# A change to a kernel

A Trainium2 kernel in raw Bass. Each change is traced through the code before it is run; then its result is given, and at the end why.

## The inputs

From the reference program:

~~~python
D_MODEL = 2048
BATCH = 1
SEQ = 256
DEPTH = 1
MIX_WIDTH = D_MODEL
CONV_WIDTH = MIX_WIDTH // 2
CONV_GROUPS = 8
CONV_K = 3
ATTN_WIDTH = MIX_WIDTH - CONV_WIDTH
N_DIFF_HEADS = 8
DIFF_DK = ATTN_WIDTH // N_DIFF_HEADS // 2
DIFF_DV = 2 * DIFF_DK
FFN_DIM = 5632
Q_BLOCK = 128
EPS = 1e-6
IN_COLS = 3 * CONV_WIDTH + 3 * ATTN_WIDTH
kernel_name = "hybrid_conv_diffattn_macaron_block"
_drawn_inputs = setup_inputs
def setup_inputs(seed: int = 0) -> dict:
    key = jax.random.key(seed)
    ks = jax.random.split(key, 20)
    f32 = jnp.float32
    def w(k, shape, fan_in):
        return jax.random.normal(k, shape, f32) * fan_in ** -0.5
    def gain(k, shape):
        return 1.0 + 0.05 * jax.random.normal(k, shape, f32)
    return {
        "x": jax.random.normal(ks[0], (BATCH, SEQ, D_MODEL), f32),
        "ffn1_norm": gain(ks[1], (DEPTH, D_MODEL)),
        "ffn1_w_gate": w(ks[2], (DEPTH, D_MODEL, FFN_DIM), D_MODEL),
        "ffn1_w_up": w(ks[3], (DEPTH, D_MODEL, FFN_DIM), D_MODEL),
        "ffn1_w_down": w(ks[4], (DEPTH, FFN_DIM, D_MODEL), FFN_DIM),
        "mix_norm": gain(ks[5], (DEPTH, D_MODEL)),
        "w_in": w(ks[6], (DEPTH, D_MODEL, IN_COLS), D_MODEL),
        "conv_w": w(ks[7], (DEPTH, CONV_K, CONV_WIDTH), CONV_K),
        "lambda_q1": 0.1 * jax.random.normal(ks[8], (DEPTH, DIFF_DK), f32),
        "lambda_k1": 0.1 * jax.random.normal(ks[9], (DEPTH, DIFF_DK), f32),
        "lambda_q2": 0.1 * jax.random.normal(ks[10], (DEPTH, DIFF_DK), f32),
        "lambda_k2": 0.1 * jax.random.normal(ks[11], (DEPTH, DIFF_DK), f32),
        "subln_w": gain(ks[12], (DEPTH, DIFF_DV)),
        "w_out": w(ks[13], (DEPTH, MIX_WIDTH, D_MODEL), MIX_WIDTH),
        "ffn2_norm": gain(ks[14], (DEPTH, D_MODEL)),
        "ffn2_w_gate": w(ks[15], (DEPTH, D_MODEL, FFN_DIM), D_MODEL),
        "ffn2_w_up": w(ks[16], (DEPTH, D_MODEL, FFN_DIM), D_MODEL),
        "ffn2_w_down": w(ks[17], (DEPTH, FFN_DIM, D_MODEL), FFN_DIM),
        "final_norm": gain(ks[18], (D_MODEL,)),
    }
def setup_inputs(seed=0):
    import zlib
    import numpy as np
    out = dict(_drawn_inputs(seed))
    spreads = {}
    factors = {'lambda_k1': 8.0, 'lambda_q2': 8.0, 'subln_w': 2.925, 'ffn2_norm': 3.661}
    for name, (base, spread) in spreads.items():
        noise = np.random.default_rng([zlib.crc32(name.encode()), seed]).standard_normal(out[name].shape)
        drawn = base * np.exp(spread * noise) if base else spread * noise
        out[name] = __import__('jax').numpy.asarray(drawn.astype(out[name].dtype))
    for name, factor in factors.items():
        out[name] = (out[name] * factor).astype(out[name].dtype)
    return out
~~~

## The kernel

This version passes the check below. Parts that the changes do not touch are left out, as marked.

~~~python
import concourse.bass as bass
from concourse import mybir
from contextlib import ExitStack
F32 = mybir.dt.float32
F32R = mybir.dt.float32r
I32 = mybir.dt.int32
ALU = mybir.AluOpType
ACT = mybir.ActivationFunctionType
P = 128
QUADS = 4
MOVED = 16 * QUADS * QUADS
D = 2048
SEQ = 256
TT = SEQ // P
FFN = 5632
HEADS = 8
DV = 128
DK = 64
KD = D // P
KF = FFN // P
W = 512
KC = 2
RING = 4
CD = KD // KC
CF = KF // KC
GROUPS = FFN // W
XG = D // W
BT = W // P
HALF = 1024
J = HALF // W
HJ = W // DV
# ... lines 32 to 41 left out
PAIRED = {Q: K, V: B}
# ... lines 43 to 47 left out
G, U, P1, P2, P3, P4, P5, P6, P7 = "G", "U", "P1", "P2", "P3", "P4", "P5", "P6", "P7"
# ... lines 49 to 71 left out
def forms_of(ffn, c):
    n, m = problems(ffn, c), problems(ffn, c + 1)
    out = []
    rest = [(c, p, q) for p in (P2, P4) for q in range(n)]
    chain = [(c + 1, p, q) for p in CHAIN for q in range(m)]
    after = LAST_AFTER if c == FIRST else CHAIN_AFTER.get((n, m), ())
    late = [(c, p, 0) for p in LATE] if (ffn, c) in LATE_AFTER else []
    more = [(c, p, 0) for p in MORE] if (ffn, c) in MORE_AFTER else []
    for kind, extra, after in ((G, rest + late, REST_AFTER.get(n, ()) + LATE_AFTER.get((ffn, c), ())),
                               (U, chain + more, after + MORE_AFTER.get((ffn, c), ()))):
# ... lines 82 to 92 left out
def mix_unit(u):
    if u in PAIRED:
        return (0, P1, 1, P5, 2, P3, 3, P6, 4, P7, P2, P4, 5)
# ... lines 96 to 100 left out
def skipped_chunks(u):
    return CD - len([k for k in mix_unit(u) if k not in CHAIN + (P2, P4)])
# ... lines 103 to 110 left out
def out_unit(g):
    if g == OUT_PAIR:
        return (0, P1, 1, P5, 2, P3, 3, P6, 4, P7, P2, 5, P4)
    return tuple(range(CD - out_skipped(g)))
def out_skipped(g):
    return 2 if g in (OUT_PAIR, OUT_PAIR + 1) else 0
def out_last(g):
    return out_unit(g)[-1]
# ... lines 119 to 126 stand in the diff
CH_FFN2 = CH_OUT + len(OUT_FORMS)
CH_END = CH_FFN2 + FORMS[1]
BLOCK_FORMS = {ch + f for ffn, ch in enumerate((CH_FFN1, CH_FFN2)) for f in range(FORMS[ffn]) if FFN_ORDER[ffn][f][1] not in (G, U)}
BLOCK_FORMS |= {CH_MIX + f for f, (_, _, k) in enumerate(MIX_ORDER) if k in CHAIN + (P2, P4)}
BLOCK_FORMS |= {CH_OUT + f for f, (_, k) in enumerate(OUT_FORMS) if k in CHAIN + (P2, P4)}
FORM_OF_RAW = [f for f in range(CH_END) if f not in BLOCK_FORMS]
RAW_OF = {f: m for m, f in enumerate(FORM_OF_RAW)}
# ... lines 134 to 156 left out
PR_DOWN1 = PR_FFN1 + GROUPS
PR_MIX = PR_DOWN1 + XG // 2
PR_OUT = PR_MIX + 3 * J
PR_FFN2 = PR_OUT + XG // 2
PR_DOWN2 = PR_FFN2 + GROUPS
TURNED_XM = 2 * XG
TURNED_X2 = TURNED_XM + 2 + HEADS
TB_X1 = 0
TB_XM = TB_X1 + 2 * XG
TB_HEAD = TB_XM + 2 * XG
TB_X2 = TB_HEAD + HEADS
# ... lines 168 to 176 left out
def hybrid_block(nc, x_in, wg1, wu1, wd1, w_in, w_out, wg2, wu2, wd2, gf, columns, lambdas, out):
    ctx = ExitStack()
    with ctx:
# ... lines 180 to 252 left out
        turn_in = sb("turn_in", [P, TT, W])
# ... lines 254 to 315 left out
        bank = [ctx.enter_context(nc.psum_tensor(f"bank{i}", [P, W], F32)) for i in range(8)]
        T_LOW, T_HIGH = (4, 5), (6, 7)
# ... lines 318 to 342 left out
        x_stored = sem("x_stored")
# ... lines 344 to 348 left out
        drained = [sem("drained_first"), sem("drained_second")]
        turned = sem("turned")
        turned_hi = sem("turned_hi")
        turned_lo = sem("turned_lo")
        squares_ready = sem("squares_ready")
# ... lines 354 to 356 left out
        block_turned = sem("block_turned")
        block_moved = sem("block_moved")
# ... lines 359 to 363 left out
        x_saved = sem("x_saved")
# ... lines 365 to 395 left out
        def _(sp):
            def load(f, w, pair, col):
# ... lines 398 to 400 left out
                src = w[0].rearrange("(k p) n -> p k n", p=P)[:, KC * pair:KC * pair + KC, bass.ds(col, W)]
                sp.dma_start(raw[m % RING][:], src).then_inc(raw_loaded[m % RING], 16)
            def load_x(g, rows=x_in[0]):
                src = rows.rearrange("(t p) n -> p t n", p=P)[:, :, g * W:(g + 1) * W]
                sp.dma_start(x[:, :, g * W:(g + 1) * W], src).then_inc(x_loaded[g], 16)
            def load_block(to, loaded, src_of, pair):
                w, col = src_of
                src = w[0].rearrange("(k p) n -> p k n", p=P)[:, KC * pair:KC * pair + KC, col:col + W]
                sp.dma_start(to[:], src).then_inc(loaded, 16)
# ... lines 410 to 418 left out
            def feed_mix(j, u):
                for k in mix_unit(u):
# ... lines 421 to 428 left out
                    if u == K and k == 4:
                        sp.wait_ge(lo_ready, CH_MIX + MIX_AT[j, Q, P4] + 1)
# ... lines 431 to 433 left out
                    if u == X and j + 1 < J:
                        if k == 1:
                            sp.wait_ge(lo_ready, CH_MIX + MIX_AT[j, V, P4] + 1)
# ... lines 437 to 441 left out
            def feed(ch, ffn, wg, wu, wd):
# ... lines 443 to 446 left out
                def block_free(c, p, q):
                    if c == FIRST:
                        sp.wait_ge(lo_ready, ch + AT[ffn, c - 2, P4, 1] + 1)
                        sp.wait_ge(chunk_used, ch + AT[ffn, c - 2, P7, 1] + 1)
                    elif c == LAST:
                        sp.wait_ge(chunk_used, ch + AT[ffn, FIRST, G, 0])
                        if q == 0:
                            sp.wait_ge(lo_ready, ch + AT[ffn, FIRST, {P7: L7, P4: L4}[p], 0] + 1)
# ... lines 455 to 475 left out
                def load_late_b12(c):
                    if c == FIRST:
                        sp.wait_ge(chunk_used, ch + AT[ffn, FIRST, G, 0])
                    else:
                        sp.wait_ge(lo_ready, ch + AT[ffn, LAST, P4, 0] + 1)
                    load_block(first_late_b12, late_b12_loaded, ups(c), problem_chunks(c, problems(ffn, c))[0])
                def load_late_b22(c):
                    if c == FIRST:
                        sp.wait_ge(chunk_used, ch + AT[ffn, GROUPS - 1, P4, 0] + 1)
# ... lines 485 to 517 left out
                for c in range(ROUNDS):
# ... lines 519 to 547 left out
                    elif n == 1 and m == 2:
                        load_b12(c + 1, 0)
                        sp.wait_ge(squares_ready, XG)
                        sp.wait_ge(turned, 2 * XG)
# ... lines 552 to 577 left out
                        up(c, 3)
                        up(c, 4)
                        up(c, 5)
                    elif m:
                        up(c, 1)
                        load_b12(c + 1, 0)
                        if ffn:
                            sp.wait_ge(x_stored, 16 * XG)
                        else:
                            sp.wait_ge(squares_ready, XG)
                            sp.wait_ge(turned, 2 * XG)
                        load_b12(c + 1, 1)
                        up(c, 2)
                        load_b22(c + 1, 0)
                        load_b22(c + 1, 1)
                        up(c, 3)
# ... lines 594 to 599 left out
                    else:
                        for k in range(1, plain_chunks(ffn, c)):
# ... lines 602 to 611 left out
                            if ch == CH_FFN1 and c == LAST and k == 11:
                                sp.wait_ge(kept_added, 2)
                                sp.wait_ge(chunk_used, ch + AT[ffn, LAST, P4, 1] + 1)
# ... lines 615 to 619 left out
                    if c + 1 < ROUNDS:
                        last = plain_chunks(ffn, c + 1) - 1
                        for k in range(last):
# ... lines 623 to 638 left out
                            if c + 1 == FIRST and k == 7:
                                sp.wait_ge(lo_ready, ch + AT[ffn, FIRST, P4, 0] + 1)
# ... lines 641 to 651 left out
            def first_chunk(w):
                src = w[0].rearrange("(k p) n -> p k n", p=P)
# ... lines 654 to 656 left out
                sp.dma_start(raw[0][:, 0], src[:, 0, 0:W]).then_inc(half_loaded, 16)
                sp.dma_start(x[:, :, h:W], rows[:, :, h:W]).then_inc(x_loaded[0], 16)
                sp.dma_start(raw[0][:, 1], src[:, 1, 0:W]).then_inc(raw_loaded[0], 16)
# ... lines 660 to 689 left out
            for t in range(TT):
                for g in (1, 0, 3):
                    sp.wait_ge(scaled[g % 2], (t * XG + g) // 2 + 1)
                    cs = slice(g * W, (g + 1) * W)
                    sp.dma_start(out[0, t * P:(t + 1) * P, cs], x[:, t, cs]).then_inc(stored, 16)
            sp.wait_ge(stored, 16 * XG * TT)
        @block.tensor
        def _(pe):
# ... lines 698 to 739 left out
            def drained_before(second, pair):
                if pair > 0:
                    pe.wait_ge(drained[second], pair * TT)
            def mark_written(f, ffn, first):
                if ffn:
                    pe.wait_ge(squares_ready, 3 * XG)
# ... lines 746 to 849 left out
            def mix_product(j, u, p):
# ... lines 851 to 853 left out
                if p == P1:
                    pe.wait_ge(drained[1], (PR_MIX + 3 * j + u // 2) * TT)
# ... lines 856 to 859 left out
                if p == P3:
# ... lines 861 to 869 left out
                if p == P4:
                    product(f, 1, a_hi[1][1], a_lo[1][1])
            def first_unit():
                for kk in range(KC):
# ... lines 874 to 878 left out
                    if kk == 0:
                        pe.wait_ge(turned_lo, TB_X1 + 1)
# ... lines 881 to 886 left out
            def banks_free(pair, second):
                if not (isinstance(pair, int) and pair == 0):
                    pe.wait_ge(drained[second], pair * TT)
            def turn(src, banks, t, done):
                for b in range(2):
                    for kk in range(2):
                        blk = 2 * b + kk
                        mm = pe.transpose(bank[banks[b]][:, kk * SEQ + t * P:kk * SEQ + (t + 1) * P],
# ... lines 895 to 905 stand in the diff
                    pe.wait_ge(x_half if b == 0 else x_loaded[0], 16)
                for kk in range(2):
                    for t in range(TT):
                        mm = pe.transpose(bank[banks[b]][:, kk * SEQ + t * P:kk * SEQ + (t + 1) * P],
                                          x[:, t, g * W + (2 * b + kk) * P:g * W + (2 * b + kk + 1) * P], ident[:])
                mm.then_inc(turned, 1)
            def turn_x(g):
                if g >= 2:
                    pe.wait_ge(turned_lo, TB_X1 + 2 * (g - 1))
# ... lines 915 to 917 left out
            def feed_round(ch, pr, ffn, tbx, c, start=False, early=None):
                for g, kind, k in forms_of(ffn, c):
# ... lines 920 to 928 left out
                    second = kind == U
                    last = plain_chunks(ffn, c) - 1
                    if k == 0 and problems(ffn, c) and not second:
                        pe.wait_ge(snapped, snaps_before(ffn, c) + 4)
                    if k == 0 and not problems(ffn, c):
                        drained_before(second, pr + c - (c > 0))
# ... lines 935 to 942 left out
                    if c == 0 and kind == G:
                        pe.wait_ge(turned_lo, tbx + k + 1)
                    if ffn and c == LAST and second and k > last - RING + 1:
                        continue
                    if ffn and c == LAST and second and k == last - RING + 1:
                        for t in range(TT):
                            for kk in range(k, last + 1):
                                pe.wait_ge(lo_ready, ch + AT[ffn, c, kind, kk] + 1)
                                chunk(ch + AT[ffn, c, kind, kk], ffn, c, second, kk, opens=False, ends=(kk == last), tiles=(t,))
# ... lines 952 to 997 left out
            def scores(hb, h, j):
                if h == 0:
                    pe.wait_ge(part_moved, MOVED * (3 * j + 2))
# ... lines 1001 to 1004 left out
                for c in range(2):
                    cs = slice(c * DK, (c + 1) * DK)
# ... lines 1007 to 1016 left out
            def head_out(hb, h, pair):
                pe.wait_ge(attn_copied, hb + h + 1)
                if h == 0:
                    pe.wait_ge(drained[0], (pair + 2) * TT)
# ... lines 1021 to 1025 left out
            def turn_head(hb, tb, h):
                pe.wait_ge(heads_scaled, hb + h + 1)
                pe.wait_ge(turned_lo, tb + h)
                for t in range(TT):
                    mm = pe.transpose(bank[4][:, t * P:(t + 1) * P], head[:, t], ident[:])
                mm.then_inc(turned, 1)
# ... lines 1032 to 1039 left out
            def turn_gated(j):
                for t in range(TT):
                    pe.wait_ge(drained[1], (PR_MIX + 3 * j + 2) * TT + t + 1)
                    turn(part_s[C], (5, 6), t, conv_turned)
            for j, u, k in MIX_ORDER:
                pair, hb, tb = PR_MIX + 3 * j, HJ * j, TB_HEAD + HJ * j
                if k in CHAIN + (P2, P4):
# ... lines 1047 to 1050 left out
                elif k == 0:
                    banks_free(pair + u // 2, u % 2)
                if u == Q and k == 0:
                    pe.wait_ge(turned_lo, TB_XM + 2 * (XG - 1))
                if u == Q and skipped_chunks(u) + k >= CD - 2:
# ... lines 1056 to 1062 stand in the diff
                    s = CD * (u - B) + step
                    for h in range(HJ):
                        if s == 5 * h + 5:
                            head_out(hb, h, pair)
                        if s == 5 * h + 8:
                            turn_head(hb, tb, h)
# ... lines 1069 to 1072 left out
            def ready(k):
                if k in (0, 2, 3):
                    pe.wait_ge(turned_lo, TB_X2 - (HJ, 0, HJ // 2, 0)[k])
                if k == 4:
                    pe.wait_ge(conv_lo, 1)
                if k == 6:
# ... lines 1079 to 1085 stand in the diff
                m = RAW_OF[f]
                act.wait_ge(raw_loaded[m % RING], ring_count(m))
                if f >= RING:
                    act.wait_ge(chunk_used, f - RING + 1)
                act.activation(w_hi[f % RING][:], raw[m % RING][:], ACT.Copy).then_inc(hi_ready, 1)
            def high_product(f, ffn, c, p, q):
# ... lines 1092 to 1094 left out
                elif p == P3:
# ... lines 1096 to 1098 left out
                else:
                    act.wait_ge(summed[q], SUMS * n + {P5: 1, P6: 2, P7: 3, P4: 4}[p])
# ... lines 1101 to 1117 left out
            def high_mix(f):
                j, u, p = MIX_ORDER[f] if f < MIX_FORMS else (J, Q, f - MIX_FORMS)
                if p not in CHAIN + (P2, P4):
# ... lines 1121 to 1125 left out
                elif p == P3:
# ... lines 1127 to 1129 left out
                else:
                    act.wait_ge(summed[0], SUMS * n + {P5: 1, P6: 2, P7: 3, P4: 4}[p])
                act.wait_ge(chunk_used, CH_MIX + f - RING + 1)
                act.activation(w_hi[(CH_MIX + f) % RING][:], mix_form_in(p), ACT.Copy).then_inc(hi_ready, 1)
            def keep_part(j, u, p):
                second = PAIRED[u]
# ... lines 1136 to 1145 left out
            def split_x(tb, banks, gain, hi, k0, halves=range(2), whole=None):
                for b in halves:
                    act.wait_ge(turned, tb + b + 1)
# ... lines 1149 to 1159 left out
            def split_hidden(hid, c):
                act.wait_ge(hid_moved[hid // GROUPS], MOVED * (c + 1))
# ... lines 1162 to 1172 left out
            def scale_last(t):
                act.wait_ge(x_saved, 3 * XG + 1 + t)
                act.wait_ge(rstd_ready, 4 + t)
                for g in range(0, XG, 2):
                    cs = slice(g * W, (g + 1) * W)
                    act.activation(x[:, t, cs], x[:, t, cs], ACT.Copy, scale=rstd[:, t:t + 1]).then_inc(scaled[0], 1)
                act.wait_ge(scaled[0], (t + 1) * XG // 2)
                act.dma_start(out[0, t * P:(t + 1) * P, cs], x[:, t, cs]).then_inc(stored, 16)
            def squares(src, q, waits, junk, last=False):
                if not (isinstance(q, int) and q == 0):
                    act.wait_ge(sums_taken, q)
                for t in range(TT):
                    waits(t)
                    a = act.activation(junk[t], src[:, t], ACT.Square, accum_out=sq[:, t:t + 1])
                    if last:
                        a.then_inc(last_squares, 1)
                        act.wait_ge(last_squares, t + 1)
                        act.wait_ge(sums_scaled, 1)
                        act.activation(orstd[:, t:t + 1], sq[:, t:t + 1], ACT.Sqrt, bias=ssum[:, t:t + 1], scale=1.0 / D)\
                           .then_inc(last_roots, 1)
                        scale_last(t)
                if not last:
                    a.then_inc(squares_ready, 1)
            def unit_done(ch_end, pair, second, t):
                if t == 0:
                    act.wait_ge(upper_done, pair * 2 + second + 1)
                else:
                    act.wait_ge(chunk_used, ch_end)
            def feed_round(ch, pr, ffn, norm, c, start=False, early=None):
                n, m, nx = problems(ffn, c), problems(ffn, c + 1), c + 1
                q0, r = (XG, 3 * XG)[ffn], (0, 2 * XG)[ffn]
                def squared(g):
                    squares(turn_in, q0 + g, lambda t: act.wait_ge(drained[g % 2], (pr + GROUPS + g // 2) * TT + t + 1),
                            (bank[4][:], bank[5][:]), last=(ffn == 1 and g == XG - 1))
                def gated(t):
                    unit_done(ch + AT[ffn, c, G, plain_chunks(ffn, c) - 1] + 1, pr + c, 0, t)
                    act.activation(gate[:, t], bank[4 * (c % 2) + t][:], ACT.Silu, scale=rstd[:, t:t + 1]).then_inc(drained[0], 1)
                def free_before(second):
                    if pr + c > 0:
                        act.wait_ge(drained[second], (pr + c) * TT)
# ... lines 1213 to 1228 left out
                for i, (g, kind, k) in enumerate(ahead_of(ffn, c)):
# ... lines 1230 to 1246 left out
                    if c == 0:
                        if at == (1, P1, 0):
                            split_tokens(1, 0, token_use(ffn, 1, 0) + 1)
                        if at == (0, U, 2):
                            act.wait_ge(rstd_ready, norm)
                            if pr > 0:
                                act.wait_ge(drained[1], pr * TT)
# ... lines 1254 to 1368 left out
            def split_last(tb, r):
                act.wait_ge(gcol_ready, r + XG)
                split_x(tb, T_HIGH, gcol, xT_hi, BT * (XG - 1))
            def split_block(r, g):
                act.wait_ge(gcol_ready, r + g + 1)
                act.wait_ge(block_moved, MOVED * (r * (XG - 1) // XG + g + 1))
# ... lines 1375 to 1379 left out
            def high_out(f):
                p = OUT_FORMS[f][1] if f < len(OUT_FORMS) else None
                if p not in CHAIN + (P2, P4):
# ... lines 1383 to 1386 left out
                elif p == P3:
# ... lines 1388 to 1390 left out
                else:
                    act.wait_ge(summed[0], SUMS * OUT_GROUPS_BEFORE + {P5: 1, P6: 2, P7: 3, P4: 4}[p])
                act.wait_ge(chunk_used, CH_OUT + f - RING + 1)
                act.activation(w_hi[(CH_OUT + f) % RING][:], out_form_in(p), ACT.Copy).then_inc(hi_ready, 1)
            def project(pr, q, r, early):
                for f, (g, k) in enumerate(OUT_FORMS):
                    high_out(f + RING)
                    if g == 0:
                        early(k)
                    if (g, k) in OUT_BLOCK_AT:
                        split_block(r, OUT_BLOCK_AT[g, k])
# ... lines 1402 to 1408 stand in the diff
                    act.wait_ge(conv_turned, 2 * j + b + 1)
                    act.activation(upad[:, 2 * b:2 * b + 2, 2:SEQ + 2], bank[5 + b][:].rearrange("p (a n) -> p a n", a=2),
                                   ACT.Copy).then_inc(conv_copied, 1)
            def split_conv(j):
                act.wait_ge(conv_ready, j + 1)
# ... lines 1414 to 1432 left out
            for f, (j, u, k) in enumerate(MIX_ORDER):
                pair, hb, tb = PR_MIX + 3 * j, HJ * j, TB_HEAD + HJ * j
# ... lines 1435 to 1438 left out
                if u == C and k == CD - 1:
                    for t in range(TT):
                        unit_done(CH_MIX + MIX_AT[j, u, k] + 1, pair + u // 2, u % 2, t)
                        act.activation(part_s[u][:, t], bank[2 * (u % 2) + t][:], ACT.Copy,
                                       scale=rstd[:, t:t + 1]).then_inc(drained[u % 2], 1)
                for step in mix_steps(u, k) if k not in CHAIN + (P2, P4) else ():
                    s = CD * (u - B) + step
                    for h in range(HJ):
# ... lines 1447 to 1453 left out
                        if s == 5 * h + 8:
                            act.wait_ge(turned, TURNED_XM + 2 + hb + h + 1)
# ... lines 1456 to 1470 left out
                if u == V and k == 2:
                    act.wait_ge(part_moved, MOVED * (3 * j + 1))
# ... lines 1473 to 1486 left out
        def _(dve):
            steps = Steps(dve, vector_step)
            link = steps.link
            def low(f, src=None):
                dve.wait_ge(hi_ready, f + 1)
                if src is None:
                    src = raw[RAW_OF[f] % RING]
# ... lines 1494 to 1516 left out
            def mix_tokens(ch):
                dve.wait_ge(turned_lo, TB_XM + 2)
# ... lines 1519 to 1521 left out
            def out_tokens():
                tiles = slice(OUT_TILES, OUT_TILES + 2 * KC)
                dve.wait_ge(chunk_used, CH_MIX + MIX_AT[J - 1, V, P7] + 1)
                dve.wait_ge(turned_lo, TB_HEAD + HJ)
# ... lines 1526 to 1534 left out
            def token_blocks(c, q, ch, ffn):
                s = sums_of_tokens(c, q)[0]
                k = KC * problem_chunks(c, q)[0]
                if c < GROUPS:
                    dve.wait_ge(turned_lo, (TB_X1, TB_X2)[ffn] + 2 * XG)
                    if ffn == 0:
                        dve.sem_inc(token_sums[q], 1)
# ... lines 1542 to 1569 left out
            def split_x(tb, banks, gain, hi, lo, k0, halves=range(2), ready=False):
                for b in halves:
                    if not ready:
                        dve.wait_ge(turned_hi, tb + b + 1)
# ... lines 1574 to 1580 left out
                    v.then_inc(turned_lo, 1)
# ... lines 1582 to 1584 left out
            def turn_quads(src, done):
                for t in range(TT):
                    v = turn_half(src, t)
                v.then_inc(done, 1)
# ... lines 1589 to 1602 left out
            def add_squares(q):
                if not (isinstance(q, int) and q == 0):
                    dve.wait_ge(sums_taken, q)
                dve.wait_ge(squares_ready, q + 1)
                dve.tensor_tensor(ssum[:], ssum[:], sq[:], ALU.add).then_inc(sums_taken, 1)
            def norm_factor(groups_before):
                dve.wait_ge(sums_taken, groups_before)
                inverse_root(nv[:], ssum[:], rstd[:], D)
                dve.sem_inc(rstd_ready, 1)
                link(dve.memset(ssum[:], 0.0))
            def finish(t):
# ... lines 1614 to 1619 left out
                dve.sem_inc(rstd_ready, 1)
                dve.wait_ge(x_saved, 3 * XG + 1 + t)
                for g in range(1, XG, 2):
                    cs = slice(g * W, (g + 1) * W)
                    dve.tensor_scalar(x[:, t, cs], x[:, t, cs], rstd[:, ts], None, ALU.mult).then_inc(scaled[1], 1)
            def unit_done(ch_end, pair, second, t):
                if t == 0:
                    dve.wait_ge(upper_done, pair * 2 + second + 1)
                else:
                    dve.wait_ge(chunk_used, ch_end)
            def times_gate(ffn, pr, c):
                if problems(ffn, c - 1):
                    dve.wait_ge(drained[0], (pr + c) * TT)
                    dve.wait_ge(drained[1], (pr + c) * TT)
                    link(dve.tensor_tensor(turn_in[:], turn_in[:], gate[:], ALU.mult))
            def feed_round(ch, pr, ffn, c, start=False, early=None):
                n, m, nx, hid = problems(ffn, c), problems(ffn, c + 1), c + 1, GROUPS * ffn
                (b11, b12, b22), q0, r = blocks(nx), (XG, 3 * XG)[ffn], (0, 2 * XG)[ffn]
                def add_kept(g):
# ... lines 1639 to 1641 left out
                    cs = slice(g * W, (g + 1) * W)
                    dve.tensor_tensor(x[:, :, cs], x[:, :, cs], kept_down[:], ALU.add).then_inc(kept_added, 1)
                def settle(g):
                    b, second, end = GROUPS + g // 2, g % 2, ffn and g == XG - 1
                    dve.wait_ge(squares_ready, q0 + g)
                    dve.wait_ge(x_saved, r + g + 1)
                    dve.wait_ge(x_loaded[g], 48 if ffn else 32)
                    dve.wait_ge(late_added, LATE_SUMS * (late_before(ffn, b) + late_problems(ffn, b)))
                    if g % 2:
                        dve.wait_ge(kept_added, 2 * ffn + g // 2 + 1)
                    if g > 0 and not ffn:
                        dve.wait_ge(turned_lo, TB_XM + 2 * g)
                    if g == 0:
                        dve.wait_ge(hid_lo, hid + GROUPS)
                    if end:
                        dve.wait_ge(sums_taken, 4 * XG - 1)
                        dve.tensor_scalar(ssum[:], ssum[:], 1.0 / D, EPS, ALU.mult, ALU.add).then_inc(sums_scaled, 1)
                        dve.wait_ge(sums_scaled, 1)
                    for t in range(TT):
                        unit_done(ch + AT[ffn, b, U if second else G, plain_chunks(ffn, b) - 1] + 1, pr + b, second, t)
                        dve.scalar_tensor_tensor(out=turn_in[:, t], in0=bank[4 * (b % 2) + 2 * second + t][:], scalar=0.5,
                                                 in1=x[:, t, g * W:(g + 1) * W], op0=ALU.mult, op1=ALU.add)\
                           .then_inc(drained[second], 1)
                        if end:
                            finish(t)
                def turn_block(g):
                    dve.wait_ge(drained[g % 2], (pr + GROUPS + g // 2 + 1) * TT)
                    turn_quads(turn_in, block_turned)
# ... lines 1670 to 1687 left out
                def late_add(i, more=0):
# ... lines 1689 to 1691 left out
                    cs = slice(g * W, (g + 1) * W)
# ... lines 1693 to 2028 left out
            def split_last(tb):
                split_x(tb + 2 * (XG - 1), T_HIGH, gcol, xT_hi, xT_lo, BT * (XG - 1))
            def split_block(tb, g):
                for b in range(BT):
                    if b % 2 == 0:
                        dve.wait_ge(turned_hi, tb + 2 * g + b // 2 + 1)
                    for t in range(TT):
                        ts = slice(t * P, (t + 1) * P)
                        v = dve.scalar_tensor_tensor(
                            out=xT_lo[:, BT * g + b, ts].rearrange("p (q i) -> p q i", q=QUADS), in0=turned_in[:, :, b, t],
                            scalar=gcol[:, b:b + 1], op0=ALU.mult, op1=ALU.subtract,
                            in1=xT_hi[:, BT * g + b, ts].bitcast(F32).rearrange("p (q i) -> p q i", q=QUADS))
                    if b % 2:
                        v.then_inc(turned_lo, 1)
            def low_out(f):
# ... lines 2044 to 2046 left out
                low(CH_OUT + f, out_form_in(p) if p in CHAIN + (P2, P4) else None)
# ... lines 2048 to 2051 left out
                if p == P3:
# ... lines 2053 to 2064 left out
            def out_add(i):
                p, of, far, t = ((P1, 5, 0, 0), (P5, 4, 1, 1), (P6, 5, 1, 0), (P3, 4, 1, 0), (P7, 5, 0, 1), (P7, 5, 1, 1))[i]
                cs = slice((OUT_PAIR + far) * W, (OUT_PAIR + far + 1) * W)
                dve.wait_ge(x_saved, 1 + XG)
                dve.wait_ge(chunk_used, CH_OUT + OUT_AT[OUT_PAIR, p] + 1)
                if i in (3, 5):
                    dve.wait_ge(out_added, {3: 3, 5: 2}[i])
# ... lines 2072 to 2096 stand in the diff
                        if k == 4:
                            out_add(3)
                        if k == P7:
                            out_add(4)
                        if k == P2:
                            out_add(5)
                    low_out(f + RING)
                    if g == 0:
# ... lines 2105 to 2114 stand in the diff
                    dve.wait_ge(conv_copied, 2 * j + 2)
                for b in range(BT):
                    if tap == 0:
                        v = dve.tensor_scalar(conv[:, b], upad[:, b, 0:SEQ], cw[:, 0, b:b + 1], None, ALU.mult)
                    else:
                        v = dve.scalar_tensor_tensor(out=conv[:, b], in0=upad[:, b, tap:tap + SEQ], scalar=cw[:, tap, b:b + 1],
                                                     in1=conv[:, b], op0=ALU.mult, op1=ALU.add)
                link(v)
            def times_b(j):
                dve.wait_ge(part_moved, MOVED * (3 * j + 3))
                link(dve.tensor_tensor(by_quads(conv[:]), by_quads(conv[:]), by_rows(bT[:]), ALU.mult))
                dve.sem_inc(conv_ready, 1)
            def split_conv(j):
                dve.wait_ge(conv_hi, j + 1)
                dve.sem_inc(conv_free, 1)
# ... lines 2130 to 2139 left out
            def lambda_dots():
                dve.wait_ge(lam_loaded, 16)
                for n in range(2):
                    link(dve.tensor_tensor_reduce(lam_rows[:, 2 * n], lam_rows[:, 2 * n], lam_rows[:, 2 * n + 1], 1.0, 0.0,
                                                  ALU.mult, ALU.add, lam_dot[:, n:n + 1]))
                dve.sem_inc(lam_dots, 1)
                link(dve.tensor_scalar(sub_col[:], cols[:, COL_SUB:COL_SUB + 1], 1.0 - LAMBDA_INIT, None, ALU.mult))
# ... lines 2147 to 2149 left out
            dve.wait_ge(turned, 1)
            for k in range(2):
                v = dve.tensor_scalar(xT_hi[:, k], bank[T_LOW[0]][:, k * SEQ:(k + 1) * SEQ], cols[:, k:k + 1], None, ALU.mult)
            v.then_inc(half_turned, 1)
            dve.wait_ge(half_turned, 1)
            dve.sem_inc(turned_hi, 1)
# ... lines 2156 to 2169 left out
            for f, (j, u, k) in enumerate(MIX_ORDER):
                pair, hb, tb = PR_MIX + 3 * j, HJ * j, TB_HEAD + HJ * j
                if f + 1 == MIX_FORMS or MIX_ORDER[f + 1][1] != u:
                    if u == X:
                        dve.wait_ge(drained[0], (pair + 3) * TT)
                        for t in range(TT):
                            unit_done(CH_MIX + f + 1, pair + 2, 1, t)
                            dve.scalar_tensor_tensor(out=part_s[C][:, t], in0=bank[2 + t][:], scalar=rstd[:, t:t + 1],
                                                     in1=part_s[C][:, t], op0=ALU.mult, op1=ALU.mult)\
                               .then_inc(drained[1], 1)
                    elif u != C:
                        dve.wait_ge(snapped, mix_snaps_before(j, u) + 4)
                        for t in range(TT):
                            unit_done(CH_MIX + f + 1, pair + u // 2, u % 2, t)
                            dve.scalar_tensor_tensor(out=part_s[u][:, t], in0=bank[2 * (u % 2) + t][:], scalar=rstd[:, t:t + 1],
                                                     in1=part_s[u][:, t], op0=ALU.mult, op1=ALU.add)\
                               .then_inc(drained[u % 2], 1)
                for step in mix_steps(u, k) if k not in CHAIN + (P2, P4) else ():
                    s = CD * (u - B) + step
                    for h in range(HJ):
# ... lines 2190 to 2197 left out
                        if s == 5 * h + 8:
                            dve.wait_ge(turned_hi, tb + h + 1)
                            tile = bass.ds(j * HJ + (KD // 2 + h), 1)
                            dve.scalar_tensor_tensor(out=yT_lo[:, tile, :].rearrange("p a n -> p (a n)"),
                                                     in0=bank[4][:, 0:SEQ], scalar=sub_col[:, 0:1],
                                                     in1=yT_hi[:, tile, :].rearrange("p a n -> p (a n)").bitcast(F32),
                                                     op0=ALU.mult, op1=ALU.subtract).then_inc(turned_lo, 1)
                        if s == 5 * h + 1:
                            dve.wait_ge(scores_ready, n)
                            dve.memset(spare[:], 0.0)
                            for c in range(2):
                                for t in range(TT):
                                    cs = slice(t * P, t * P + (t + 1) * P)
# ... lines 2211 to 2213 left out
                            dve.tensor_scalar(negmax[:], rowmax[:], -SCALE, None, ALU.mult).then_inc(masked, 1)
                        if s == 5 * h + 2:
# ... lines 2216 to 2218 left out
                            for t in range(TT):
                                cs = slice(t * P, t * P + (t + 1) * P)
                                link(dve.tensor_scalar(attn[:, cs], probs[:, 0, cs], rinv[:, t:t + 1], None, ALU.mult))
                            for t in range(TT):
                                cs = slice(t * P, t * P + (t + 1) * P)
# ... lines 2224 to 2229 left out
                if u in (K, V, C) and k == 0:
                    n = (K, V, C).index(u)
                    dve.wait_ge(drained[(u - 1) % 2], (pair + (u - 1) // 2 + 1) * TT)
                    if 3 * j + n > 0:
                        dve.wait_ge(part_moved, MOVED * (3 * j + n))
                    turn_quads(part_s[u - 1], part_turned)
# ... lines 2236 to 2248 left out
            project(PR_OUT, 2 * XG, XG, last_conv)
            for c in range(ROUNDS):
                feed_round(CH_FFN2, PR_FFN2, 1, c, early=(lambda: split_last(TB_X2)) if c == 0 else None)
        @block.gpsimd
        def _(pool):
# ... lines 2254 to 2268 left out
            def keep_x(g):
                pool.wait_ge(x_saved, 1 + XG + g + 1)
                dst = x_kept.rearrange("(t p) n -> p t n", p=P)[:, :, g * W:(g + 1) * W]
                pool.dma_start(dst, x[:, :, g * W:(g + 1) * W]).then_inc(x_stored, 16)
            def save(pr, tb, gain, r):
                for g in range(XG):
                    n = (XG - 1) * r + g + 1
# ... lines 2276 to 2286 stand in the diff
            def move_hidden(f):
                for c in range(1, GROUPS + 1):
                    pool.wait_ge(hid_turned, f * GROUPS + c)
                    move(turned_in, hid_moved[f])
# ... lines 2291 to 2295 left out
            pool.sem_inc(x_saved, 1)
            move_hidden(0)
            save(PR_DOWN1, TB_XM, COL_GM, 0)
# ... lines 2299 to 2303 left out
            save(PR_OUT, TB_X2, COL_G2, 1)
            def gain(g, t):
                cs = slice(g * W, (g + 1) * W)
                pool.wait_ge(drained[g % 2], (PR_DOWN2 + g // 2) * TT + t + 1)
                gains = (gfin_left, gfin_right)[g // 2][:, (g % 2) * W:(g % 2 + 1) * W]
                return pool.tensor_tensor(x[:, t, cs], turn_in[:, t], gains, ALU.mult)
            move_hidden(1)
            pool.wait_ge(chunk_used, CH_FFN2 + AT[1, FIRST, G, 0])
            for to, cs in ((gfin_left, slice(0, D // 2)), (gfin_right, slice(D // 2, D))):
                pool.dma_start(to[:], gf.rearrange("(a n) -> a n", a=1)[:, cs].broadcast_to([P, D // 2])).then_inc(gfin_loaded, 16)
            pool.wait_ge(gfin_loaded, 32)
            for g in range(XG - 1):
                for t in range(TT):
                    p = gain(g, t)
                p.then_inc(x_saved, 1)
            for t in range(TT):
                gain(XG - 1, t).then_inc(x_saved, 1)
# ... lines 2321 to 2346 left out
~~~

## The check

Each version is built for the chip and then run in the instruction-level simulator with its race detector on. The run must end, and the outputs must be finite and agree with the reference within bounds. A version can fail by a data race, a semaphore race, a deadlock, NaN or inf, wrong values, a read of memory that it has not written, or a refusal by the build. The simulator fills memory that was never written with NaN and refuses most reads of bytes that still belong to an earlier tile. The race detector takes semaphore waits and drains, with what follows from them, as order. Queue order serves between TensorE's matmuls and transposes, except in the row-tile case below; on another engine it does not order a compute instruction's write after an earlier compute instruction's read, whatever the distance. It also counts as data races, when nothing orders them, two engines on one PSUM bank and 32-partition quadrant, reads included; two matmuls from different row tiles of one tiling mode into one bank and quadrant; and two Pool instructions in which different Q7 cores both read or both write the same 16 partitions, the cores being counted from each operand's start partition. A wait on an engine's compute instruction covers its earlier compute instructions. Most reads of SBUF or PSUM bytes last written under another tensor's name are refused, padding included.

## Change 1, to the kernel above

~~~diff
--- before.py
+++ after.py
@@ -119,8 +119,9 @@
 OUT_PAIR = 1
 OUT_FORMS = [(g, k) for g in range(XG) for k in out_unit(g)]
 OUT_AT = {form: f for f, form in enumerate(OUT_FORMS)}
-OUT_BLOCK_AT = {(1, P3): 0, (3, 0): 1, (3, 6): 2}
-OUT_SETTLED_AT = {(0, 7): 0, (1, P4): 1, (3, 0): 2, (3, 7): 3}
+OUT_BLOCK_AT = {(2, 0): 0, (3, 0): 1, (3, 6): 2}
+OUT_SETTLED_AT = {(0, 7): 0, (1, P4): 1, (2, 5): 2, (3, 7): 3}
+OUT_TURNED_AT = {(0, 7): 0, (1, P4): 1, (3, 0): 2}
 CH_FFN1 = 0
 CH_MIX = CH_FFN1 + FORMS[0]
 CH_OUT = CH_MIX + MIX_FORMS
@@ -895,11 +896,11 @@
                                           src[:, t, blk * P:(blk + 1) * P], ident[:])
                     if t == TT - 1:
                         mm.then_inc(done, 1)
-            def turn_drained(tb, pair, second):
+            def turn_drained(tb, pair, second, src):
                 pe.wait_ge(turned_lo, tb)
                 for t in range(TT):
                     pe.wait_ge(drained[second], pair * TT + t + 1)
-                    turn(turn_in, T_HIGH, t, turned)
+                    turn(src, T_HIGH, t, turned)
             def turn_half(b, g=0):
                 banks = T_LOW if g % 2 == 0 else T_HIGH
                 if g == 0:
@@ -1056,7 +1057,7 @@
                     pe.wait_ge(turned_lo, TB_XM + skipped_chunks(u) + k + 1)
                 mix_chunk(CH_MIX + MIX_AT[j, u, k], u, k)
                 if u == Q and k == 1 and j == 0:
-                    turn_drained(TB_XM + 2 * (XG - 1), PR_DOWN1 + XG // 2 - 1, 1)
+                    turn_drained(TB_XM + 2 * (XG - 1), PR_DOWN1 + XG // 2 - 1, 1, turn_in)
                 if u == Q and k == 0 and j > 0:
                     turn_gated(j - 1)
                 for step in mix_steps(u, k):
@@ -1079,7 +1080,7 @@
                     pe.wait_ge(conv_lo, 2)
             project(CH_OUT, PR_OUT, yT_hi, yT_lo, ready=ready, order=OUT_ORDER, early=lambda: turn_gated(J - 1))
             feed_forward(CH_FFN2, PR_FFN2, 1, TB_X2, False,
-                         early=lambda: turn_drained(TB_X2 + 2 * (XG - 1), PR_OUT + XG // 2 - 1, 1))
+                         early=lambda: turn_drained(TB_X2 + 2 * (XG - 1), PR_OUT + XG // 2 - 1, 1, x[:, :, (XG - 1) * W:]))
         @block.scalar
         def _(act):
             def high(f):
@@ -1402,7 +1403,7 @@
                     if (g, k) in OUT_SETTLED_AT:
                         b = OUT_SETTLED_AT[g, k]
                         dump = 6 if b < 2 else 4
-                        squares(turn_in, q + b, lambda t: act.wait_ge(drained[b % 2], (pr + b // 2) * TT + t + 1),
+                        squares(x[:, :, b * W:(b + 1) * W], q + b, lambda t: act.wait_ge(drained[b % 2], (pr + b // 2) * TT + t + 1),
                                 (bank[dump][:], bank[dump + 1][:]))
             def split_gated(j):
                 for b in range(2):
@@ -2072,25 +2073,21 @@
                 dve.tensor_tensor(x[:, t, cs], bank[of][:], x[:, t, cs], ALU.add).then_inc(out_added, 1)
             def project(pr, q, r, early):
                 def settle(b):
-                    dve.wait_ge(squares_ready, q + b)
-                    dve.wait_ge(x_saved, r + b + 1)
-                    if b > 0:
-                        dve.wait_ge(turned_lo, TB_X2 + 2 * b)
+                    cs = slice(b * W, (b + 1) * W)
+                    dve.wait_ge(x_saved, r + 1)
                     if b in (OUT_PAIR, OUT_PAIR + 1):
                         dve.wait_ge(out_added, LATE_SUMS)
                     for t in range(TT):
                         unit_done(CH_OUT + OUT_AT[b, out_last(b)] + 1, pr + b // 2, b % 2, t)
-                        dve.scalar_tensor_tensor(out=turn_in[:, t], in0=bank[2 * (b % 2) + t][:], scalar=1.0,
-                                                 in1=x[:, t, b * W:(b + 1) * W], op0=ALU.mult, op1=ALU.add)\
-                           .then_inc(drained[b % 2], 1)
-                    if b < XG - 1:
-                        dve.wait_ge(drained[b % 2], (pr + b // 2 + 1) * TT)
-                        turn_quads(turn_in, block_turned)
+                        dve.scalar_tensor_tensor(out=x[:, t, cs], in0=bank[2 * (b % 2) + t][:], scalar=1.0,
+                                                 in1=x[:, t, cs], op0=ALU.mult, op1=ALU.add).then_inc(drained[b % 2], 1)
+                def turn_block(b):
+                    dve.wait_ge(drained[b % 2], (pr + b // 2 + 1) * TT)
+                    dve.wait_ge(block_moved, MOVED * (XG - 1 + b))
+                    turn_quads(x[:, :, b * W:(b + 1) * W], block_turned)
                 for f, (g, k) in enumerate(OUT_FORMS):
-                    if (g, k) in OUT_SETTLED_AT and g != 3:
+                    if (g, k) in OUT_SETTLED_AT:
                         settle(g)
-                    if (g, k) == (3, 7):
-                        settle(3)
                     if g == OUT_PAIR:
                         if k == P1:
                             out_add(0)
@@ -2105,10 +2102,10 @@
                         early(k)
                     if (g, k) in OUT_BLOCK_AT:
                         split_block(TB_X2, OUT_BLOCK_AT[g, k])
-                    if (g, k) == (3, 0):
-                        settle(2)
-                    if (g, k) in OUT_SETTLED_AT and OUT_SETTLED_AT[g, k] < XG - 1:
-                        add_squares(q + OUT_SETTLED_AT[g, k])
+                    if (g, k) in OUT_TURNED_AT:
+                        turn_block(OUT_TURNED_AT[g, k])
+                    if (g, k) in OUT_SETTLED_AT and g < XG - 1:
+                        add_squares(q + g)
             def convolve(j, tap):
                 if tap == 0:
                     dve.wait_ge(cw_ready, j + 1)
@@ -2276,11 +2273,15 @@
                     pool.wait_ge(turned_lo, tb + 2 * g)
                     pool.tensor_copy(gcol[:], cols[:, gain + BT * g:gain + BT * g + BT]).then_inc(gcol_ready, 1)
                     pool.wait_ge(drained[g % 2], (pr + g // 2 + 1) * TT)
-                    pool.tensor_copy(x[:, :, g * W:(g + 1) * W], turn_in[:]).then_inc(x_saved, 1)
+                    if r == 0:
+                        pool.tensor_copy(x[:, :, g * W:(g + 1) * W], turn_in[:]).then_inc(x_saved, 1)
+                    else:
+                        pool.sem_inc(x_saved, 1)
                     if g < XG - 1:
                         pool.wait_ge(block_turned, n)
-                        pool.wait_ge(squares_ready, XG * (r + 1) + g + 1)
-                        pool.wait_ge(x_saved, 1 + XG * r + g + 1)
+                        if r == 0:
+                            pool.wait_ge(squares_ready, XG * (r + 1) + g + 1)
+                            pool.wait_ge(x_saved, 1 + XG * r + g + 1)
                         move(turned_in, block_moved)
                     if r == 1:
                         keep_x(g)
~~~

### Trace

1. The diff, hunk by hunk.
 - Tables: `OUT_BLOCK_AT` block 0 moves from (1, P3) to (2, 0); `OUT_SETTLED_AT` block 2 moves from (3, 0) to (2, 5); `OUT_TURNED_AT` is new.
 - PE: `turn_drained` takes `src`. Mix passes `turn_in`; FFN2 passes `x[:, :, 1536:]`, into banks 6 and 7.
 - ACT: out-projection `squares` reads `x` block b. Dump banks stay 6/7 or 4/5.
 - DVE: `settle` adds into `x` in place. It drops its `squares_ready` and `turned_lo` waits and waits `x_saved >= r + 1`. `turn_block` is new, with a wait on `block_moved`.
 - DVE: calls of `turn_block` and `add_squares(q + g)`.
 - Pool `save`, r = 1: the copy becomes `pool.sem_inc(x_saved, 1)`, and the `squares_ready` and `x_saved` waits before `move` go.

2. Do the table entries exist? `out_unit(2)` is `range(8 - 2)`, so (2, 5) is its last form and `out_last(2)` = 5. Units 0 and 3 end at 7, unit 1 at P4. Each settle therefore stands at the last form of its unit, and the dictionary value equals g. All four keys exist.

3. Can `settle(2)` at (2, 5) stall? It runs before `low_out(f + 4)` and needs chunk f, whose low half was made four forms earlier. ACT runs `high_out(f+4)`, waiting `chunk_used` up to f, before `squares`, so DVE's later low is fed. `squares` 2 waits `sums_taken >= 10`, given by `add_squares(9)` at (1, P4). DVE then waits `squares_ready >= 11`. No cycle.

4. Is `x` safe to update? `x_saved` is 1 from the first `sem_inc` plus 4 from r = 0, so `>= 5` covers all copies into x. Blocks 1 and 2 also wait `out_added >= LATE_SUMS`, after every `out_add`. Each element is read and written by one DVE instruction, and `turn_block` and `squares` wait on `drained`.

5. Can the `sem_inc` overtake a copy's increment? Before its first r = 1 increment, Pool waits on `drained[0]`, given by `settle(0)`, which itself waited for 5. So counts 6 to 9 come in order. `keep_x(0)` waits 6, `keep_x(3)` waits 9, and the data are ready through `drained`.

6. The block pipeline, r = 1. `turn_block(0)` at (0, 7) waits 3*256, the moves of r = 0. Pool sees `block_turned >= 4` and moves block 0. `turn_block(1)` at (1, P4) waits 4*256, that move. Pool g = 1 first waits `turned_lo >= TB_X2 + 2`, given by `split_block` 0 at (2, 0), which needs `block_moved` 4*256 and `gcol_ready` 5, both already possible. At (3, 0) DVE splits block 1, then turns block 2 after 5*256. Block 2 is split at (3, 6). No wait needs its own successor.

7. Are the waits dropped in Pool needed? They kept `move(turned_in, ...)` from overwriting what squares and the copy read in `turn_in`, which suggests shared bytes. For r = 1 neither reads `turn_in` any more. The earlier `split_block` readers are covered by `turned_lo >= tb + 2 * g`, whose DVE split follows `turned_hi`. This closes.

8. Dump banks. `squares` 2 writes banks 4 and 5 earlier than before. The pair's products there are read by `out_add`; all six are counted before `settle(2)`, and ACT waits for its `drained`. The PE's reuse in FFN2 waits `squares_ready >= 3 * XG` in `mark_written`. Banks 6 and 7 for blocks 0 and 1 keep their places.

9. Operands. `x[:, :, b*W:(b+1)*W]` indexed with `[:, t]` is 512 contiguous fp32 on 128 partitions of SBUF. PE reads SBUF legally, and one SBUF plus one PSUM input is legal for VectorE. `turn_half` is left out, but it receives the same shape.

10. `x` now has later readers: who overwrites its bytes next? FFN2's `settle` waits `x_loaded[g] >= 48`, and FFN1's waits 32, so x is reloaded during each FFN; `keep_x` exists to save it to DRAM first. In SP's `feed`, `load_b12(c + 1, 1)` is guarded by `if ffn: sp.wait_ge(x_stored, 16 * XG)`, else by `squares_ready >= XG` and `turned >= 2 * XG`. The FFN1 pair names exactly the squares and PE turns that read x in place. The FFN2 form names only the `keep_x` DMAs, formerly x's last readers. So that load appears to reuse x's bytes; its target is left out.

11. Does `x_stored >= 64` cover the new readers? `keep_x(3)` is issued after `drained[1]` from `settle(3)`. ACT's `squares` 3 and the PE's `turn_drained(..., x[:, :, 1536:])` wait on the same `drained`, so they run beside that DMA. `x_stored` orders neither.

12. Can another chain cover them? Before this load SP issues `up(c, 1)`; with c = 0 it is the tenth raw chunk of the round, and its ring slot was last held by G5 (eight G chunks, RING 4). A slot wait on `lo_ready` of G5 would need `hi_ready` of G5. ACT makes that after `squares` 3, because at (3, 7) it has only reached G3. So the squares are covered, as is DVE's `turn_block`.

13. And the PE turn? `high` of G5 waits only for chunk G1. G6 is the first chunk whose `pe.wait_ge(turned_lo, tbx + k + 1)` needs the last block, so the turn may stand anywhere before G6. Its call in `feed_round` is left out. Its counterpart in the mix stands after chunk Q 1 (`if u == Q and k == 1 and j == 0`). After G1, neither `chunk_used` through G1 nor `x_stored` covers its transposes. A DMA write under x's last quarter would then be unordered with a PE read of x. If the turn comes before G1 ends, or the load takes another quarter of x, it closes; those lines are left out.

14. Weighing. Counts, banks, `turned_in` and deadlock all close. The one exposed place is the FFN2 load guarded by `x_stored` alone, while the PE now reads `x[:, :, 1536:]` directly and no printed line makes SP wait for that turn. Forecast: a data race between that SP load and the transposes, with a pass possible if hidden placement orders them.

Verdict before the run: it fails with a data race (chance of passing: 41 in 100).

### Result

The version failed with a data race.

~~~text
RaceCondition: Single-core race (core 0)
WRITE(second_b12) without proper synchronization with prior op READ(x) which is PE instruction #4736, but this WRITE is only synchronized with PE instructions through #4731. The current op is SDMA packets on HWDGE queue of SP (qSPDynamicHW) engines 0,1,2,3,4,5,6,7,8,9,10,11,12,13,14,15 (#416 on engine 0).
Prior Instruction I-6827 :  PE Matmult wait:S[drained_second]>=42 out=[dt.float32@bank6_set+128:[[512, 128], [1, 128]]] in=[dt.float32@ident_set:[[128, 128], [1, 128]], dt.float32@x_set+3584:[[4096, 128], [1, 128]]] start_tensor_calc=True stop_tensor_calc=True is_transpose=True tile_size=(128, 128) tile_position=(0, 0) 
Current Instruction I-866 :  SP DMACopy wait:S[x_stored]>=64 out=[dt.float32@second_b12_set:[[1024, 128], [512, 2], [1, 512]]] in=[dt.float32@in_ffn2_w_up_dram_set+5767680:[[5632, 128], [720896, 2], [1, 512]]] queue=qSPDynamicHW mode=Copy oob_is_err=True cce_op=AluOpType.bypass single_packet=False ant_dge_precooked=True  update:S[b12_loaded1]+=16
~~~

## Trying a fix

Step 13 found it: the READ(x) is `turn_drained`'s transpose, #4736, at x_set+3584, block 3 of token tile 1. SP's WRITE(second_b12) waits `x_stored >= 64` and is synchronized with PE only through #4731. SP must wait for `turned` at `TURNED_X2 + 2` = 20, plus the squares, as FFN1's branch does.

~~~diff
--- before.py
+++ after.py
@@ -585,4 +585,6 @@
                         if ffn:
                             sp.wait_ge(x_stored, 16 * XG)
+                            sp.wait_ge(squares_ready, 3 * XG)
+                            sp.wait_ge(turned, TURNED_X2 + 2)
                         else:
                             sp.wait_ge(squares_ready, XG)
~~~

`turned` reaches 8, 10, 18 and, after this turn, 20, so the wait covers every transpose; the turn's `turned_lo` wait also covers `turn_block`. `squares_ready` reaches 12 after the last squares. Neither producer needs a later SP load, if the turn stands before G6, so deadlock is unlikely. What remains is a left-out early writer of x's bytes, or a later fault hidden by this race. Chance of passing: 85 in 100.

The patched version passed the check.

The run confirms that SP's load is ordered after the transposes and that no fault was hidden behind the race; the patched version was not run on a chip. The `turned` wait cures the fault and gives up the load's freedom to run beside the turn. The cause's "plus the squares" is not shown to be needed: no run tested the `turned` wait alone, and step 12 has likely cover for those reads. The turn's place before G6 rested on left-out lines.

## Why change 1 failed

The deciding rule comes from the check: a DMA write must be ordered, by waits or drains and what follows from them, after an engine's earlier read of the same bytes. `x_stored` counts only the `keep_x` DMAs, which need `drained` but not the transposes.

Before change 1 the PE and `squares` read `turn_in`, so the `keep_x` DMAs were the last readers of `x` there that the wait had to cover. The Trainium skill's architecture page calls unsynchronised concurrent access a real hazard, so a chip could transpose loaded weights.

The trace in hindsight. The forecast before the first run was right. Steps 10, 11 and 13 decided it, and they hold: the load guarded by `x_stored`, the PE turn beside the last `keep_x`, and no other chain that reaches the transposes.

Step 10 inferred the shared bytes, and the message confirms them. Step 13 left the turn's place open; the message does not name the place, but it shows that what SP had waited for reaches only PE #4731, short of the reported transpose. Step 12's chain for the squares rests on left-out SP lines, and the patched run neither confirms nor refutes it, since the patched version waits for the squares directly. The trace named no second fault, and the patched version showed none.

To carry over. When a change moves readers from a staging buffer to a long-lived one, look for every later write into bytes that share the latter and check that it is ordered after the new readers, by waits or drains and what follows from them, and not only after the old last one.
